# A change to a kernel

A Trainium2 kernel in raw Bass. Each change is traced through the code before it is run; then its result is given, and at the end why.

## The inputs

From the reference program:

~~~python
D_MODEL = 1024
BATCH = 1
SEQ = 512
DEPTH = 2
N_MIXERS = 2
N_MLA_LAYERS = (DEPTH + N_MIXERS - 1) // N_MIXERS
N_RNN_LAYERS = DEPTH // N_MIXERS
N_HEADS = 16
Q_LORA = 384
KV_LORA = 256
QK_NOPE = 64
QK_ROPE = 32
QK_HEAD = QK_NOPE + QK_ROPE
V_HEAD = 64
ROPE_THETA = 10000.0
Q_BLOCK = 128
D_RNN = D_MODEL
RNN_BLOCKS = 4
RNN_BW = D_RNN // RNN_BLOCKS
CONV_W = 4
LRU_C = 8.0
N_EXPERTS = 32
N_GROUPS = 8
EXPERTS_PER_GROUP = N_EXPERTS // N_GROUPS
TOP_K = 2
D_EXPERT = 512
MOE_BLOCK = 128
EPS = 1e-6
kernel_name = "hybrid_mla_rglru_grouped_moe_adaln"
~~~

The reference program's inputs, by name, type and shape:

~~~text
x: float32 [1, 512, 1024]
c: float32 [1, 1024]
positions: int32 [1, 512]
norm_mix: float32 [2, 1024]
norm_ffn: float32 [2, 1024]
w_ada: float32 [2, 1024, 6144]
b_ada: float32 [2, 6144]
mla_w_in: float32 [1, 1024, 672]
mla_q_a_norm: float32 [1, 384]
mla_kv_a_norm: float32 [1, 256]
mla_w_q_b: float32 [1, 384, 1536]
mla_w_kv_b: float32 [1, 256, 2048]
mla_q_norm: float32 [1, 96]
mla_k_norm: float32 [1, 96]
mla_w_o: float32 [1, 1024, 1024]
rnn_w_in: float32 [1, 1024, 2048]
rnn_conv_w: float32 [1, 4, 1024]
rnn_conv_b: float32 [1, 1024]
rnn_lam_f: float32 [1, 1024]
rnn_w_rf: float32 [1, 4, 256, 256]
rnn_b_rf: float32 [1, 1024]
rnn_w_if: float32 [1, 4, 256, 256]
rnn_b_if: float32 [1, 1024]
rnn_lam_b: float32 [1, 1024]
rnn_w_rb: float32 [1, 4, 256, 256]
rnn_b_rb: float32 [1, 1024]
rnn_w_ib: float32 [1, 4, 256, 256]
rnn_b_ib: float32 [1, 1024]
rnn_w_o: float32 [1, 1024, 1024]
w_router: float32 [1024, 32]
router_bias: float32 [32]
moe_w_gu: float32 [2, 32, 1024, 1024]
moe_w_dn: float32 [2, 32, 512, 1024]
~~~

## The kernel

This version passes the check below. Parts that the changes do not touch are left out, as marked.

~~~python
from contextlib import ExitStack
import numpy as np
import concourse.bass as bass
from concourse import mybir
P = 128
F32 = mybir.dt.float32
I32 = mybir.dt.int32
ALU = mybir.AluOpType
ACT = mybir.ActivationFunctionType
AX = mybir.AxisListType
D = 1024
SEQ = 512
KT = D // P
TT = SEQ // P
# ... lines 15 to 71 left out
VROW = {}
# ... lines 73 to 80 left out
STAGES = {}
# ... lines 82 to 84 left out
    STAGES[name] = len(OWNER)
# ... lines 86 to 119 left out
_stage("norm2", "AD" * 4)
_stage("xb0", "DD")
for _b in range(NBLK):
    _stage(f"gate_r{_b}", "AA")
    if _b < NBLK - 1:
        _stage(f"xb{_b + 1}", "DD")
# ... lines 126 to 129 left out
def before_in_bank(g):
    return max((n for n in range(g) if BANK[n] == BANK[g]), default=-1)
# ... lines 132 to 134 left out
def trunk(nc, x, c, positions, norm_mix, norm_ffn, w_ada, b_ada, mla_w_in, mla_q_a_norm, mla_kv_a_norm,
# ... lines 136 to 139 left out
    with ctx:
# ... lines 141 to 152 left out
        x_tok = sb("x_tok", [P, TT, D])
        gate_bc = sb("gate_bc", [P, 2, D])
        ident = sb("ident", [P, P])
        ones = sb("ones", [P, P])
        before = sb("before", [P, P])
# ... lines 158 to 172 left out
        ss = sb("ss", [P, TT])
        std = sb("std", [P, TT])
        rstd = sb("rstd", [P, TT])
        eps = sb("eps", [P, 1])
# ... lines 177 to 270 left out
        xn_rnn = view(arena, 10240, TT, D)
# ... lines 272 to 306 left out
        acc1 = acc1 + [acc1_last]
        xn_moe = view(arena, 12288, TT, D)
        xg = view(arena, 12288, 2, D)
        xgT = view(arena, 14336, 2, KT, P)
        yo = view(arena, 16384, 4, QD)
        hsil = view(arena, 17408, 2, QF)
        hmid = view(arena, 17664, 2, QF)
        hmidT = view(arena, 17920, 2, P)
        y_pair = [view(t, 0, 2, 2 * D) for t in ring_dn]
        lam_c = sb("lam_c", [P, 2, KT])
        first_s = sb("first_s", [P, 4])
        S = {}
        for name in (
                "x_in", "c_in", "rows_in", "misc_in", "brow_in", "pool_const", "mrow_set", "mrow_in", "c_ready", "ada_in0", "ada_in1",
                "ada_in2", "ada_in3", "cols_made", "ffn_in", "more_pe", "more_pool",
                "ada_used", "unit", "a_free", "d_free", "dve_order", "act_order", "pool_order", "pool_step", "cols_set",
                "mod_ready", "resid_ready", "ss_ready", "rstd_ready", "xn_ready", "w_in_in", "w_qb_in", "w_kvb_in",
# ... lines 324 to 330 stand in the diff
                "stage_in2", "stage_used", "acc1_zero", "acc1_bias", "y_in0", "y_in1", "y_in2", "y_in3", "ov_done", "out_done",
                "wx_in", "wg_in", "wr_in", "xc_ready", "gz_ready", "gs_ready", "gelu_ready", "t_ready", "rc_ready", "st_ready",
                "y_ready", "lam_abs", "lam_exp"):
            S[name] = ctx.enter_context(nc.semaphore(name))
        OV = [{n: ctx.enter_context(nc.semaphore(f"more{l}_{n}")) for n in (
            "w_in", "idx", "gathered", "xT_made", "xT_ready", "gu_done", "sil", "hmid", "hmidT",
            "dn_done", "yo", "scattered")} for l in range(2)]
        block = ctx.enter_context(nc.Block())
        def bank(g):
            return ps[:, BANK[g], :]
        def chunk(u, k):
            return slice(k, D, KT) if u else slice(k * P, (k + 1) * P)
        def counts(value):
            return not (isinstance(value, int) and value <= 0)
        def emptied(g):
            who, n = evacuated(g)
            return S["a_free" if who == "A" else "d_free"], n
        def last_of(name, count):
            return {OWNER[g]: g for g in range(STAGES[name], STAGES[name] + count)}.values()
# ... lines 350 to 353 left out
            def then(ins):
                n[0] += 1
                ins.then_inc(S[name], 1)
                eng.wait_ge(S[name], n[0])
# ... lines 358 to 360 left out
        NORM_XN = (xn_mla, xn_moe, xn_rnn, xn_moe)
# ... lines 362 to 385 left out
        def _(sp):
# ... lines 387 to 395 left out
            sp.dma_start(x_tok[:, :, :], x[0].rearrange("(i p) d -> p i d", p=P)).then_inc(S["x_in"], 16)
# ... lines 397 to 420 left out
            for l in range(2):
                if l == 0:
# ... lines 423 to 438 left out
                    sp.wait_ge(S["cond_saved"], 16 * TILES)
                    sp.dma_start(GU[2].rearrange("p k n -> p (k n)"), gu_rows(l, 2)).then_inc(S["gu_in2"], 16)
                    sp.dma_start(DN[2].rearrange("p k n -> p (k n)"), dn_rows(l, 2)).then_inc(S["dn_in2"], 16)
                else:
                    sp.dma_start(w_o, rnn_w_o[0].rearrange("(k p) n -> p k n", p=P)).then_inc(S["w_o_in"], 16)
                    for b in range(1, NBLK):
                        sp.wait_ge(S["unit"], STAGES[f"xb{b - 1}"] + 2)
# ... lines 446 to 466 left out
                sp.wait_ge(S["order_ready"], l + 1)
# ... lines 468 to 493 left out
            for i in range(TT):
                sp.wait_ge(S["resid_ready"], 3 * TT + i + 1)
                sp.dma_start(out_rows[i], x_tok[:, i, :]).then_inc(S["out_done"], 16)
            sp.wait_ge(S["out_done"], 16 * TT)
        @block.gpsimd
        def _(pool):
# ... lines 500 to 502 left out
            then(g.memset(ident[:, :], 0.0))
            then(g.memset(ones[:, :], 1.0))
            then(g.memset(pick[:, :, :], 0.0))
            then(g.affine_select(out=ident[:, :], in_=ident[:, :], compare_op=ALU.not_equal, fill=1.0, base=0,
# ... lines 507 to 529 left out
            g.memset(eps[:, :], EPS).then_inc(S["pool_const"], 1)
# ... lines 531 to 555 left out
            for l in range(2):
# ... lines 557 to 566 left out
                pool.wait_ge(S["xn_saved"], 16 * TT * (l + 1))
# ... lines 568 to 622 left out
        def _(pe):
            mm, tr = nc.tensor.matmul, nc.tensor.transpose
# ... lines 625 to 629 left out
            tr(bank(g)[:, 0:NVROW], vrows[:, :], ident[0:NVROW, 0:NVROW]).then_inc(S["unit"], 1)
            tr(bank(g + 1)[:, 0:48], brows[:, :], ident[0:48, 0:48]).then_inc(S["unit"], 1)
            tr(bank(g + 2)[:, 0:7], mrows[:, :], ident[0:7, 0:7]).then_inc(S["unit"], 1)
            def sum_columns(g, acc, dst0, u):
                for k in range(KT):
                    last = mm(bank(g)[:, dst0 + k:dst0 + k + 1], acc[:, chunk(u, k)], ones[:, 0:1],
# ... lines 636 to 643 left out
            def norm_transposes(u, ks=range(KT)):
                xn = NORM_XN[u]
                for k in ks:
                    g = STAGES[f"norm{u}"] + k
                    if before_in_bank(g) >= 0:
                        pe.wait_ge(*emptied(before_in_bank(g)))
                    for i in range(TT):
                        if k == 0:
                            pe.wait_ge(S["xn_ready"], 4 * u + i + 1)
                        last = tr(bank(g)[:, i * P:(i + 1) * P], xn[:, i, chunk(u, k)], ident[:, :])
                    last.then_inc(S["unit"], 1)
            def shift_logits(l):
                g = STAGES[f"shift{l}"]
                pe.wait_ge(*emptied(before_in_bank(g)))
                pe.wait_ge(S["route_ready"], l + 1)
                mm(bank(g)[:, 0:NE], ones[:, :], shift_sum, start=True, stop=True).then_inc(S["unit"], 1)
            def tile_transposed(l, i):
                pe.wait_ge(S["resid_ready"], 8 * l + i + 1)
                for part in range(2):
                    g = STAGES[f"tile{l}_{i}"] + part
                    pe.wait_ge(*emptied(before_in_bank(g)))
                    for k in range(4):
                        last = tr(bank(g)[:, k * P:(k + 1) * P], x_tok[:, i, chunk(1, 4 * part + k)], ident[:, :])
                    last.then_inc(S["unit"], 1)
            def tile_logits(l, i):
                g = STAGES[f"logits{l}_{i // (TT - 1)}"]
                if i in (0, TT - 1):
                    pe.wait_ge(*emptied(before_in_bank(g)))
                for part in range(2):
                    pe.wait_ge(*emptied(STAGES[f"tile{l}_{i}"] + part))
# ... lines 674 to 678 left out
            def route_beside(l, n):
# ... lines 680 to 685 left out
                if n == 2 * TT - 1:
                    tile_logits(l, TT - 2).then_inc(S["unit"], 1)
                    tile_transposed(l, TT - 1)
                    tile_logits(l, TT - 1).then_inc(S["unit"], 1)
                    g = STAGES[f"fold{l}"]
                    pe.wait_ge(*emptied(before_in_bank(g)))
                    for i in range(TT):
                        if i in (0, TT - 1):
                            pe.wait_ge(*emptied(STAGES[f"logits{l}_{i // (TT - 1)}"]))
# ... lines 695 to 697 left out
            def project_out(l, src):
                for i in range(TT):
                    for hf in range(2):
                        g = STAGES[f"proj{l}_{2 * i + hf}"]
                        pe.wait_ge(*emptied(before_in_bank(g)))
# ... lines 703 to 707 left out
            for last_unit in last_of("setup", 3):
                pe.wait_ge(*emptied(last_unit))
            pe.wait_ge(S["ada_used"], 2)
            sum_columns(2, gate_bc[:, 0, :], 0, 0)
            norm_transposes(0, range(KT - 1))
# ... lines 713 to 715 left out
            norm_transposes(0, range(KT - 1, KT))
            pe.wait_ge(S["w_in_in"], 16)
            def lat_tile(i):
                for hf, width in enumerate((HALF, LAT - HALF)):
                    g = STAGES[f"lat{i}"] + hf
                    pe.wait_ge(*emptied(before_in_bank(g)))
                    for k in range(KT):
                        if i == 0 and hf == 0:
                            pe.wait_ge(*emptied(STAGES["norm0"] + k))
# ... lines 725 to 727 left out
            def lat_transposes(i):
                for last_unit in last_of(f"lat{i}", 2):
                    pe.wait_ge(*emptied(last_unit))
                for part, chunks in enumerate((range(0, 3), range(3, 5))):
                    g = STAGES[f"latT{i}"] + part
                    pe.wait_ge(*emptied(before_in_bank(g)))
                    for n, ch in enumerate(chunks):
                        last = tr(bank(g)[:, n * P:(n + 1) * P], lat[:, i, ch * P:(ch + 1) * P], ident[:, :])
                    last.then_inc(S["unit"], 1)
            def q_tile(i):
                pe.wait_ge(*emptied(STAGES[f"latT{i}"]))
                for n in range(3):
                    g = STAGES[f"q{i}"] + n
                    pe.wait_ge(*emptied(before_in_bank(g)))
# ... lines 742 to 751 left out
            for n in range(2):
                g = STAGES["ffncols0"] + n
                pe.wait_ge(*emptied(before_in_bank(g)))
# ... lines 755 to 763 left out
            pe.wait_ge(*emptied(STAGES[f"latT{TT - 1}"] + 1))
            for n in range(4):
                for i in range(TT):
                    g = STAGES["kv"] + 4 * n + i
                    pe.wait_ge(*emptied(before_in_bank(g)))
# ... lines 769 to 772 left out
            for n in range(4):
                g = STAGES["gate0"] + n
                if before_in_bank(g) >= 0:
                    pe.wait_ge(*emptied(before_in_bank(g)))
                pe.wait_ge(S["ada_used"], 2 * (n // 2 + 5))
                sum_rows(g, gate_bc[:, n // 2, :], n // 2, n % 2).then_inc(S["unit"], 1)
            for last_unit in last_of("kv", 16):
                pe.wait_ge(*emptied(last_unit))
            for last_unit in last_of("gate0", 4):
                pe.wait_ge(*emptied(last_unit))
            def head_transposes(h):
# ... lines 784 to 788 left out
                for b, src in ((0, qn), (1, kn)):
                    for i in range(TT):
                        last = tr(ps[0:QK, b, i * P:(i + 1) * P], src[:, i, :], ident[:, :])
# ... lines 792 to 803 left out
            def pair_spread(it):
                pe.wait_ge(S["rrec_ready"], 2 * it)
                for qt in range(TT):
                    for hb in range(2):
                        last = mm(ps[hb * VH:(hb + 1) * VH, 0, qt * P:(qt + 1) * P],
                                  rrec[:, hb * TT + qt:hb * TT + qt + 1].to_broadcast([P, VH]), ident[:, :],
                                  start=True, stop=True)
                last.then_inc(S["spread_done"], 1)
            def head_step(it, p, last_pair=False, tail=False):
# ... lines 813 to 833 left out
                if not (isinstance(s, int) and (s < 3 or s >= NSTEP + 3)):
# ... lines 835 to 840 left out
                    for kt in range(TT):
                        last = tr(ps[:, 6, kt * P:(kt + 1) * P], probs[(p - 3) % 4][:, kt * P:(kt + 1) * P], ident[:, :])
# ... lines 843 to 850 left out
                head_step(H // 2 - 1, p, last_pair=True)
            for p in range(4):
                head_step(H // 2, p, tail=True)
            pe.wait_ge(S["o_done"], H // 2)
            pe.wait_ge(S["w_o_in"], 16)
            project_out(0, oT)
            def conditioning_rows():
                pe.wait_ge(S["stage_used"], 6 * KT)
                for n in range(3):
                    g = STAGES["cond1"] + n
                    pe.wait_ge(*emptied(before_in_bank(g)))
                    for s_ in range(TILES):
                        ch, hf = divmod(TILES * n + s_, 2)
                        last = mm(bank(g)[s_ * ROWS:(s_ + 1) * ROWS, :], ones[:, 0:ROWS],
                                  acc1[ch][:, hf * HALF:(hf + 1) * HALF], start=True, stop=True)
                    last.then_inc(S["unit"], 1)
# ... lines 867 to 875 stand in the diff
                            g = STAGES[f"{name}{b}"] + m
# ... lines 877 to 882 stand in the diff
                    channels("xb", 0, w_xb, "wx_in")
                    for b in range(NBLK):
                        channels("gate_r", b, w_gt, "wg_in")
                        if b < NBLK - 1:
                            channels("xb", b + 1, w_xb, "wx_in")
                        pe.wait_ge(S["wr_in"], 64 * (b + 1))
                        pe.wait_ge(S["xc_ready"], b + 1)
                        for n in range(8):
                            mat, m = divmod(n, 2)
                            g = STAGES[f"rg{b}"] + n
                            if before_in_bank(g) >= 0:
                                pe.wait_ge(*emptied(before_in_bank(g)))
                            for k in range(2):
                                last = mm(bank(g), w_rg[:, 2 * mat + k, m * P:(m + 1) * P], xc_[b % 2][:, k, :],
                                          start=(k == 0), stop=(k == 1))
                            last.then_inc(S["unit"], 1)
# ... lines 899 to 901 left out
                    for ks in (range(ready), range(ready, KT)):
                        if ks[0]:
                            pe.wait_ge(S["y_ready"], NBLK)
                        for n in range(2 * TT):
                            i, hf = divmod(n, 2)
                            g = STAGES[f"proj1_{n}"]
                            if ks[0] == 0:
                                pe.wait_ge(*emptied(before_in_bank(g)))
# ... lines 910 to 915 left out
                pe.wait_ge(S["chosen_ready"], l + 1)
                g = STAGES[f"rank{l}"]
                for n in range(2):
                    pe.wait_ge(*emptied(before_in_bank(g + n)))
# ... lines 920 to 923 left out
                pe.wait_ge(S["pre_ready"], l + 1)
                mm(bank(g)[:, 0:NE], ones[:, :], chosen_sums[:, 3, 0:NE], start=True, stop=True).then_inc(S["unit"], 1)
                mm(later, ones[:, :], chosen_sums[:, 0:TT - 1, 0:NE], start=False, stop=True).then_inc(S["unit"], 1)
                for n in range(2):
                    pe.wait_ge(*emptied(STAGES[f"logits{l}_{n}"]))
                pe.wait_ge(S["hot01_ready"], TT * (l + 1))
                for k in range(KT):
                    for i in range(TT):
                        last = mm(ps[:, k // 4, (k % 4) * P:(k % 4 + 1) * P], x_tok[:, i, chunk(1, k)], hot01[:, i, :],
                                  start=(i == 0), stop=(i == TT - 1))
                last.then_inc(S["xT_made"], 1)
                def slots_products():
                    g = STAGES[f"slots{l}"]
                    for n in range(2):
                        pe.wait_ge(*emptied(before_in_bank(g + n)))
                    for n in range(2 * TT):
                        pe.wait_ge(S["hot_ready"], 2 * TT * l + n + 1)
# ... lines 941 to 943 left out
                    pe.wait_ge(S["hot_wt_ready"], l + 1)
# ... lines 945 to 948 left out
                pe.wait_ge(*emptied(STAGES[f"fold{l}"]))
                pe.wait_ge(*emptied(STAGES[f"rank{l}"]))
                if l == 0:
                    for last_unit in last_of("cond1", 3):
                        pe.wait_ge(*emptied(last_unit))
                base = NB * l
                def rows_transposed(t):
# ... lines 956 to 959 left out
                    for k in range(KT):
                        last = tr(ps[:, k // 4, (k % 4) * P:(k % 4 + 1) * P], xg[:, t % 2, chunk(1, k)],
                                  ident[:, :])
# ... lines 963 to 987 left out
                def more_blocks():
# ... lines 989 to 991 left out
                    with pe.Fori(0, MAX_EXTRA // GROUP) as group:
                        with pe.If(n_more > group * GROUP):
                            with pe.Fori(group * GROUP, group * GROUP + GROUP) as u:
                                pe.wait_ge(o["gathered"], u * 16 + 16)
                                for k in range(KT):
                                    last = tr(ps[:, k // 4, (k % 4) * P:(k % 4 + 1) * P], xg[:, MORE_SET, chunk(1, k)], ident[:, :])
# ... lines 998 to 1037 left out
        def _(act):
# ... lines 1039 to 1066 left out
            def rms_stats(u):
                xn = NORM_XN[u]
                for i in range(TT):
                    if u == 0:
                        act.wait_ge(S["x_in"], 16)
                    else:
                        act.wait_ge(S["resid_ready"], 4 * (u - 1) + i + 1)
                    last = A(xn[:, i, :], x_tok[:, i, :], ACT.Square, accum_out=ss[:, i:i + 1])
                then(last)
                A(std[:, :], ss[:, :], ACT.Sqrt, bias=eps[:, :], scale=1.0 / D).then_inc(S["ss_ready"], 1)
            def modulated(u):
                act.wait_ge(S["mod_ready"], u + 1)
                for k, g in mine(f"norm{u}", KT, "A"):
                    act.wait_ge(S["unit"], g + 1)
                    A(hT[:, k, :], bank(g), ACT.Identity, scale=scale_col[:, u, k:k + 1],
                      bias=shift_col[:, u, k:k + 1]).then_inc(S["a_free"], 1)
            rms_stats(0)
            act.wait_ge(S["rstd_ready"], 1)
            for i in range(TT):
                A(xn_mla[:, i, :], x_tok[:, i, :], ACT.Copy, scale=rstd[:, i:i + 1]).then_inc(S["xn_ready"], 1)
            modulated(0)
            def latT_out(i):
                g = STAGES[f"latT{i}"]
                act.wait_ge(S["unit"], g + 1)
                for ch in range(3):
                    last = A(latT[:, ch, i * P:(i + 1) * P], bank(g)[:, ch * P:(ch + 1) * P], ACT.Copy,
                             scale=mcols[:, ch:ch + 1])
                last.then_inc(S["a_free"], 1)
            def head_squares(n, out, in_):
                if counts(n - 1):
                    act.wait_ge(S["sq_used"], n - 1)
                A(out, in_, ACT.Square).then_inc(S["sq_ready"], 1)
            def q_tile_out(i):
                act.wait_ge(S["lat_scaled"], i + 1)
                g = STAGES[f"q{i}"]
                for n in range(3):
                    act.wait_ge(S["unit"], g + n + 1)
                    A(q_flat[:, (3 * i + n) * HALF:(3 * i + n + 1) * HALF], bank(g + n), ACT.Copy,
                      scale=lat_r[:, 0, i:i + 1]).then_inc(S["a_free"], 1)
                act.wait_ge(S["a_free"], evacuated(g + 2)[1])
                head_squares(i, sq_tmp[:, i % 2, :], q_flat[:, i * H * QK:(i + 1) * H * QK])
            for i in range(TT):
                g = STAGES[f"lat{i}"]
                act.wait_ge(S["unit"], g + 1)
                A(lat[:, i, 0:HALF], bank(g), ACT.Copy).then_inc(S["a_free"], 1)
                act.wait_ge(*emptied(g))
                act.wait_ge(*emptied(g + 1))
                then(A(lat_sq_tmp, lat[:, i, 0:QL], ACT.Square, accum_out=lat_ss[:, 0, i:i + 1]))
                then(A(lat_sq_tmp[:, 0:KVL], lat[:, i, QL:QL + KVL], ACT.Square, accum_out=lat_ss[:, 1, i:i + 1]))
                A(lat_r[:, 0, i:i + 1], lat_ss[:, 0, i:i + 1], ACT.Sqrt, bias=eps[:, :], scale=1.0 / QL)
                A(lat_r[:, 1, i:i + 1], lat_ss[:, 1, i:i + 1], ACT.Sqrt, bias=eps[:, :], scale=1.0 / KVL
# ... lines 1118 to 1120 left out
                if i == 1:
# ... lines 1122 to 1124 left out
                    A(lam_t[:, 1, :], lam_t[:, 0, :], ACT.Exp, scale=-1.0).then_inc(S["lam_exp"], 1)
# ... lines 1126 to 1129 left out
            def rk_std(n):
                act.wait_ge(S["qk_var"], n + 2)
                A(rk[:, :, 4 * n:4 * n + 4], rk[:, :, 4 * n:4 * n + 4], ACT.Sqrt, bias=eps[:, :], scale=1.0 / QK
                  ).then_inc(S["qk_std"], 1)
            for n in range(4):
                for i in range(TT):
                    g = STAGES["kv"] + 4 * n + i
                    act.wait_ge(S["unit"], g + 1)
                    A(kv_tok[:, i, 4 * n:4 * n + 4, :].rearrange("p h d -> p (h d)"), bank(g), ACT.Copy,
                      scale=lat_r[:, 1, i:i + 1]).then_inc(S["a_free"], 1)
# ... lines 1140 to 1142 left out
                if n == 0:
                    act.wait_ge(S["qk_var"], 1)
                    A(rq, rq, ACT.Sqrt, bias=eps[:, :], scale=1.0 / QK).then_inc(S["qk_std"], 1)
# ... lines 1146 to 1148 left out
            def q_out(h, hb):
                act.wait_ge(S["qkT_made"], h + 1)
                A(qT[0:QK, hb, :], ps[0:QK, 0, :], ACT.Copy, scale=q_gain[0:QK, :]).then_inc(S["qT_ready"], 1)
            def head_step(it, p, last_pair=False, tail=False):
                s = it * 8 + p
                if p % 2 == 1 and not (isinstance(s, int) and (s < 3 or s >= NSTEP + 3)):
# ... lines 1155 to 1158 left out
                    A(probsT[:, hb, :, qt * P:(qt + 1) * P], ps[:, 6, :].rearrange("p (a b) -> p a b", a=TT), ACT.Copy
                      ).then_inc(S["pT_a"], 1)
                if not tail:
# ... lines 1162 to 1168 left out
                    A(probs[p % 4], ps[:, 2 + p % 4, :], ACT.Exp, bias=nmax[:, p % 4:p % 4 + 1],
                      accum_out=rsum[:, p:p + 1]).then_inc(S["p_ready"], 1)
                if p == (3 if tail else 4) and counts(it):
                    act.wait_ge(S["spread_done"], it)
                    A(oT[:, at(it - 1), :].rearrange("p o q -> p (o q)"), ps[:, 0, :], ACT.Copy).then_inc(S["spread_out"], 1)
                if p % 4 == 2 and not tail and not (last_pair and p == 6):
                    q_out(it * 2 + p // 4 + 1, (p // 4 + 1) % 2)
            act.wait_ge(S["cols_set"], 1)
            q_out(0, 0)
            for p in range(8):
                head_step(0, p)
            with act.Fori(1, H // 2 - 1) as it:
                for p in range(8):
                    head_step(it, p)
            for p in range(8):
                head_step(H // 2 - 1, p, last_pair=True)
            for p in range(4):
# ... lines 1186 to 1192 stand in the diff
                            act.wait_ge(S["y_ready"], b - 1)
                        for m, g in mine(f"gate_r{b}", 2, "A"):
                            act.wait_ge(S["unit"], g + 1)
                            A(gate_[b % 2][:, m, :], bank(g), ACT.Copy).then_inc(S["a_free"], 1)
                        act.wait_ge(S["gz_ready"], b + 1)
                        A(gtmp, gtmp, ACT.Sigmoid, scale=GELU_SCALE).then_inc(S["gs_ready"], 1)
                        if counts(b):
                            act.wait_ge(S["y_ready"], b)
                        for n in range(8):
                            mat, m = divmod(n, 2)
                            g = STAGES[f"rg{b}"] + n
                            act.wait_ge(S["unit"], g + 1)
                            col = VROW[("b_rf", "b_if", "b_rb", "b_ib")[mat]] + 2 * b + m
                            dst = (r_s, i_s)[mat % 2][:, (mat // 2) * 2 + m, :]
                            last = A(dst, bank(g), ACT.Sigmoid, bias=vcols[:, col:col + 1])
                            last.then_inc(S["a_free"], 1)
                        act.wait_ge(S["a_free"], evacuated(STAGES[f"rg{b}"] + 7)[1])
                        for dr in range(2):
                            for m in range(2):
                                last = A(t_s[:, dr * 2 + m, :], r_s[:, dr * 2 + m, :], ACT.Tanh,
                                         scale=lam_c[:, dr, 2 * b + m:2 * b + m + 1])
                        last.then_inc(S["t_ready"], 1)
                        act.wait_ge(S["t_ready"], b + 1)
                        act.wait_ge(S["rc_ready"], b + 1)
                        A(t_s, t_s, ACT.Sqrt).then_inc(S["st_ready"], 1)
                def root(i):
                    act.wait_ge(S["resid_ready"], 8 * l + i + 1)
                    then(A(xn_moe[:, i, :], x_tok[:, i, :], ACT.Square, accum_out=ss[:, i:i + 1]))
                    A(std[:, i:i + 1], ss[:, i:i + 1], ACT.Sqrt, bias=eps[:, :], scale=1.0 / D).then_inc(S["std_ready"], 1)
                def tile_out(i):
                    for part, g in mine(f"tile{l}_{i}", 2, "A"):
                        act.wait_ge(S["unit"], g + 1)
                        A(xT[:, i % 2, part * HALF:(part + 1) * HALF], bank(g), ACT.Copy).then_inc(S["a_free"], 1)
# ... lines 1226 to 1232 stand in the diff
                A(shift_bc, bank(g)[:, 0:NE], ACT.Copy).then_inc(S["a_free"], 1)
                for i in range(TT):
                    if i == TT - 1:
                        g = STAGES[f"logits{l}_0"]
                        act.wait_ge(S["unit"], g + 1)
                        A(lgT[:, 0:(TT - 1) * P], bank(g)[:, 0:(TT - 1) * P], ACT.Copy).then_inc(S["a_free"], 1)
                    root(i)
                    tile_out(i)
                    rows_saved(i)
                act.wait_ge(S["d_free"], evacuated(STAGES[f"fold{l}"])[1])
                A(scores.rearrange("p i e -> p (i e)"), scores.rearrange("p i e -> p (i e)"), ACT.Sigmoid
                  ).then_inc(S["scores_ready"], 1)
                if l == 0:
                    for n, g in mine("cond1", 3, "A"):
                        act.wait_ge(S["unit"], g + 1)
                        A(cond_rows[:, n, :], bank(g), ACT.Copy).then_inc(S["a_free"], 1)
                    act.wait_ge(S["a_free"], evacuated(STAGES["cond1"] + 2)[1])
                    by_tile = cond_dram.rearrange("(n s) c -> s n c", s=TILES)
                    for s_ in range(TILES):
                        act.dma_start(by_tile[s_:s_ + 1], cond_rows[s_ * ROWS:s_ * ROWS + 1, :, :]
                                      ).then_inc(S["cond_saved"], 16)
                base = NB * l
                u = 2 * l + 1
                def rows_out(t):
# ... lines 1257 to 1259 left out
                    for k in range(4):
                        last = A(xgT[:, t % 2, k, :], ps[:, 0, k * P:(k + 1) * P], ACT.Identity,
                                 scale=scale_col[:, u, k:k + 1], bias=shift_col[:, u, k:k + 1])
                    last.then_inc(S["xT_a"], 1)
                rows_out(0)
                def conditioning_in():
                    act.wait_ge(S["cond_saved"], 16 * TILES)
                    chunk_of = lambda ch: cond_dram[2 * ch:2 * ch + 2, :].rearrange("h c -> (h c)")
                    act.dma_start(shift_col[:, 3, :], chunk_of(3).rearrange("(p k) -> p k", k=KT)).then_inc(S["cond_in"], 16)
                    act.dma_start(scale_col[:, 3, :], chunk_of(4).rearrange("(p k) -> p k", k=KT)).then_inc(S["cond_in"], 16)
                    act.dma_start(gate_bc[:, 0, :], chunk_of(2).partition_broadcast(P)).then_inc(S["cond_in"], 16)
                    for s_ in range(TILES):
                        part = slice(s_ * ROWS, (s_ + 1) * ROWS)
                        act.dma_start(gate_bc[part, 1, QD:2 * QD],
                                      chunk_of(5)[s_ * QD:(s_ + 1) * QD].partition_broadcast(ROWS)
                                      ).then_inc(S["cond_in"], 16)
                    act.dma_start(shift_col[:, 2, :], chunk_of(0).rearrange("(p k) -> p k", k=KT)).then_inc(S["cond_in"], 16)
                    act.dma_start(scale_col[:, 2, :], chunk_of(1).rearrange("(p k) -> p k", k=KT)).then_inc(S["cond_in"], 16)
                def more_blocks():
# ... lines 1279 to 1282 left out
                    with act.Fori(0, MAX_EXTRA // GROUP) as group:
                        with act.If(n_more > group * GROUP):
                            with act.Fori(group * GROUP, group * GROUP + GROUP) as ub:
                                act.wait_ge(o["xT_made"], ub + 1)
                                for k in range(KT):
                                    last = A(xgT[:, MORE_SET, k, :], ps[:, k // 4, (k % 4) * P:(k % 4 + 1) * P], ACT.Identity,
                                             scale=scale_col[:, u, k:k + 1], bias=shift_col[:, u, k:k + 1])
# ... lines 1290 to 1306 left out
        def _(dve):
# ... lines 1308 to 1325 left out
            def shift_out(u, g, col0, bias):
                dve.wait_ge(S["unit"], g + 1)
                src = bank(g)[:, col0:col0 + KT]
                if bias is None:
                    return v.tensor_copy(shift_col[:, u, :], src)
                return v.tensor_tensor(shift_col[:, u, :], src, bias, ALU.add)
            def scale_out(u, g, col0, bias):
# ... lines 1333 to 1335 left out
                if bias is not None:
                    then(v.tensor_tensor(scale_col[:, u, :], src, bias, ALU.add))
# ... lines 1338 to 1349 left out
            ada_half(0)
            ada_half(1)
            for n, (dst, width) in enumerate(((vcols, NVROW), (bcols, 48), (mcols, 7))):
                g = STAGES["setup"] + n
                dve.wait_ge(S["unit"], g + 1)
                v.tensor_copy(dst[:, :], bank(g)[:, 0:width]).then_inc(S["d_free"], 1)
            dve.wait_ge(S["d_free"], 3)
            dve.wait_ge(S["ss_ready"], 1)
            v.reciprocal(rstd[:, :], std[:, :]).then_inc(S["rstd_ready"], 1)
            ada_half(2)
            ada_half(3)
            dve.wait_ge(S["cols_made"], 1)
            v.tensor_tensor(shift_col[:, 0, :], ps[:, 2, 0:KT], bcols[:, CHUNKS[0] * KT:(CHUNKS[0] + 1) * KT], ALU.add)
            then(v.tensor_tensor(scale_col[:, 0, :], ps[:, 2, KT:2 * KT], bcols[:, CHUNKS[1] * KT:(CHUNKS[1] + 1) * KT],
                                 ALU.add))
            v.scalar_tensor_tensor(out=scale_col[:, 0, :], in0=scale_col[:, 0, :], scalar=1.0,
# ... lines 1366 to 1378 stand in the diff
                    v.tensor_scalar(hT[:, k, :], bank(g), scale_col[:, u, k:k + 1], shift_col[:, u, k:k + 1],
                                    ALU.mult, ALU.add).then_inc(S["d_free"], 1)
            modulated(0)
            for dr, name in enumerate(("lam_f", "lam_b")):
                lam = vcols[:, VROW[name]:VROW[name] + KT]
                part = slice(dr * KT, (dr + 1) * KT)
                then(v.tensor_scalar(lam_t[:, 2, part], lam, -1.0, 0.0, ALU.mult, ALU.max))
                then(v.tensor_scalar(lam_t[:, 3, part], lam, 0.0, None, ALU.max))
                then(v.tensor_tensor(lam_t[:, 0, part], lam_t[:, 2, part], lam_t[:, 3, part], ALU.add))
            v.tensor_copy(q_gain[0:QK, :], mcols[0:QK, 5:6]).then_inc(S["lam_abs"], 1)
            dve.wait_ge(S["lam_abs"], 1)
            v.tensor_scalar(q_gain[0:QK, :], q_gain[0:QK, :], float(QK) ** -0.5, None, ALU.mult
                            ).then_inc(S["cols_set"], 1)
            def lat_tile_out(i):
                g = STAGES[f"lat{i}"] + 1
                dve.wait_ge(S["unit"], g + 1)
                v.tensor_copy(k_pe_raw[:, i, :], bank(g)[:, LAT - ROPE - HALF:LAT - HALF])
                v.tensor_copy(lat[:, i, HALF:LAT], bank(g)[:, 0:LAT - HALF]).then_inc(S["d_free"], 1)
            def lat_scale(i):
                dve.wait_ge(S["lat_stat"], i + 1)
                v.reciprocal(lat_r[:, :, i], lat_r[:, :, i]).then_inc(S["lat_scaled"], 1)
# ... lines 1400 to 1479 left out
            v.reciprocal(rq, rq).then_inc(S["rope_done"], 1)
            for n in range(4):
# ... lines 1482 to 1489 left out
                v.reciprocal(group, group).then_inc(S["rope_done"], 1)
# ... lines 1491 to 1510 left out
            def head_step(it, p, last_pair=False, tail=False):
# ... lines 1512 to 1516 left out
                if p % 4 == 2 and not (isinstance(s, int) and s < 6):
# ... lines 1518 to 1521 left out
                    v.reciprocal(rrec[:, r * TT:(r + 1) * TT], rsum[:, r * TT:(r + 1) * TT]
# ... lines 1523 to 1554 left out
            then(v.reciprocal(z, z))
# ... lines 1556 to 1558 left out
            for odd in (13, 11, 9, 7, 5, 3, 1):
                then(v.tensor_tensor(ser, ser, z2, ALU.mult))
                then(v.tensor_scalar(ser, ser, 1.0 / odd, None, ALU.add))
            then(v.tensor_tensor(ser, ser, z, ALU.mult))
            then(v.scalar_tensor_tensor(out=ser, in0=ser, scalar=2.0, in1=lam_t[:, 2, :], op0=ALU.mult, op1=ALU.add))
            then(v.tensor_scalar(ser, ser, LRU_C / 2, None, ALU.mult))
            def route_weights(l):
                u = 2 * l + 1
                dve.wait_ge(S["mod_ready"], u + 1)
                dve.wait_ge(S["router_in"], 16)
                if l == 0:
                    v.tensor_reduce(folder, ident.rearrange("p (s e) -> p e s", s=TILES), AX.X, ALU.add)
                per_k = lambda t: t.rearrange("p (k o) -> p k o", o=1).to_broadcast([P, KT, NE])
                v.tensor_tensor(w_route, router_w[:, :, :], per_k(scale_col[:, u, :]), ALU.mult)
                then(v.tensor_tensor(w_shift, router_w[:, :, :], per_k(shift_col[:, u, :]), ALU.mult))
                v.tensor_reduce(shift_sum, w_shift.rearrange("p k e -> p e k"), AX.X, ALU.add
                                ).then_inc(S["route_ready"], 1)
# ... lines 1576 to 1581 stand in the diff
                v.tensor_copy(xT[:, i % 2, HALF:2 * HALF], bank(g)).then_inc(S["d_free"], 1)
            def logits_out(l):
                g = STAGES[f"logits{l}_1"]
                dve.wait_ge(S["unit"], g + 1)
                v.tensor_copy(lgT[:, (TT - 1) * P:SEQ], bank(g)[:, (TT - 1) * P:SEQ]).then_inc(S["d_free"], 1)
                g = STAGES[f"fold{l}"]
                dve.wait_ge(S["unit"], g + 1)
                dve.wait_ge(S["rstd_ready"], TT * (l + 1) + 1)
                dve.wait_ge(S["a_free"], evacuated(STAGES[f"shift{l}"])[1])
                for i in range(TT):
                    last = v.scalar_tensor_tensor(out=scores[:, i, :], in0=bank(g)[:, i * NE:(i + 1) * NE],
                                                  scalar=rstd[:, i:i + 1], in1=shift_bc, op0=ALU.mult, op1=ALU.add)
                last.then_inc(S["d_free"], 1)
            def residual(l):
                if l == 0:
                    dve.wait_ge(S["acc1_bias"], 48)
                for i in range(TT):
                    for hf in range(2):
                        if l == 0:
                            for j in range(3):
                                ada_row(KT + 2 * i + hf, j, 3 + j)
                        if hf and i:
                            inverse_root(l, i - 1)
                        if 2 * i + hf == 2 * TT - 1:
                            tile_out(l, TT - 2)
                        g = STAGES[f"proj{l}_{2 * i + hf}"]
                        part = slice(hf * HALF, (hf + 1) * HALF)
                        dve.wait_ge(S["unit"], g + 1)
                        v.tensor_tensor(prod[:, hf, :], bank(g), gate_bc[:, 0, part], ALU.mult
                                        ).then_inc(S["d_free"], 1)
                        dve.wait_ge(S["d_free"], evacuated(g)[1])
                        ins = v.tensor_tensor(x_tok[:, i, part], x_tok[:, i, part], prod[:, hf, :], ALU.add)
# ... lines 1614 to 1620 stand in the diff
                    then(v.memset(xb_pad[:, :, pad - 1:pad], 0.0))
                    def convolution(b):
                        xc = xc_[b % 2]
                        if counts(b - 1):
                            dve.wait_ge(S["unit"], STAGES[f"rg{b - 2}"] + 8)
                        if counts(b):
                            dve.wait_ge(S["xc_ready"], b)
                        for m, g in mine(f"xb{b}", 2, "D"):
                            dve.wait_ge(S["unit"], g + 1)
                            v.tensor_copy(xb_pad[:, m, 2:2 + SEQ], bank(g)).then_inc(S["d_free"], 1)
                        dve.wait_ge(S["d_free"], evacuated(STAGES[f"xb{b}"] + 1)[1])
                        for tap in range(4):
                            for m in range(2):
                                ch = 2 * b + m
                                w = vcols[:, VROW["conv_w"] + tap * KT + ch:VROW["conv_w"] + tap * KT + ch + 1]
                                src = xb_pad[:, m, tap:tap + SEQ]
                                if tap == 0:
                                    bias = vcols[:, VROW["conv_b"] + ch:VROW["conv_b"] + ch + 1]
                                    ins = v.tensor_scalar(xc[:, m, :], src, w, bias, ALU.mult, ALU.add)
# ... lines 1640 to 1646 left out
                    for b in range(NBLK):
# ... lines 1648 to 1653 left out
                        then(v.reciprocal(rc_s, rc_s))
# ... lines 1655 to 1708 left out
                dve.wait_ge(S["scores_ready"], l + 1)
# ... lines 1710 to 1732 left out
                dve.wait_ge(S["xn_saved"], 16 * TT * (l + 1))
# ... lines 1734 to 1739 left out
                v.tensor_tensor(chosen[:, :, :], one1, one2, ALU.add).then_inc(S["chosen_ready"], 1)
                dve.wait_ge(S["chosen_ready"], l + 1)
                then(v.tensor_tensor(chosen_sums[:, 1, 0:NE], chosen[:, 0, :], chosen[:, 1, :], ALU.add))
                then(v.tensor_tensor(chosen_sums[:, 2, 0:NE], chosen_sums[:, 1, 0:NE], chosen[:, 2, :], ALU.add))
                v.tensor_tensor(chosen_sums[:, 3, 0:NE], chosen_sums[:, 2, 0:NE], chosen[:, 3, :], ALU.add
                                ).then_inc(S["pre_ready"], 1)
# ... lines 1746 to 1750 left out
                for i in range(TT):
                    for e in range(2):
                        ins = v.tensor_scalar(hot01[:, i, e * 2 * ROWS:(e + 1) * 2 * ROWS], col_id[:, 1:2 * ROWS + 1],
                                              key01[:, i, e:e + 1], rstd[:, i:i + 1], ALU.is_equal, ALU.mult)
                    ins.then_inc(S["hot01_ready"], 1)
# ... lines 1756 to 1762 left out
                then(v.reciprocal(den[:, 0:TT], den[:, 0:TT]))
# ... lines 1764 to 1779 left out
                v.tensor_copy(order_i[0:NE, :], ord_f[0:NE, NE:NE + 1]).then_inc(S["order_ready"], 1)
# ... lines 1781 to 1821 left out
                for n in range(2 * TT):
                    v.tensor_scalar(hot_row[:, n, :], row_id[:, :], row8[:, n:n + 1], val[:, n:n + 1],
                                    ALU.is_equal, ALU.mult)
                    v.tensor_scalar(hot_col[:, n, :], col_id[:, :], col8[:, n:n + 1], None, ALU.is_equal
                                    ).then_inc(S["hot_ready"], 1)
# ... lines 1827 to 1839 left out
                ins.then_inc(S["hot_wt_ready"], 1)
# ... lines 1841 to 1851 left out
                def conditioning_set():
                    dve.wait_ge(S["cond_in"], 16 * (5 + TILES))
# ... lines 1854 to 1879 left out
                        down_out(n - 1)
                        more_blocks()
                    if n == TILES:
                        down_out(n - 1)
                        rows_out(1)
                    if l == 0 and n == 3 * TILES:
                        conditioning_set()
                    if n % TILES == TILES - 1 and n >= TILES and n // TILES + 1 < NU:
                        rows_out(n // TILES + 1)
                    if n >= 2:
                        hmid_out(n)
                    if n not in (0, TILES, MORE_BLOCK + 1):
                        down_out(n - 1)
                down_out(NB - 1)
                for i in range(TT):
                    dve.wait_ge(S[f"y_in{i}"], 16 * (l + 1))
# ... lines 1896 to 1901 stand in the diff
        'rnn_b_ib', 'rnn_w_o', 'w_router', 'router_bias', 'moe_w_gu', 'moe_w_dn']
_OUTS = [((1, 512, 1024), 'float32')]
def kernel(**inputs):
    import numpy as _np
    import concourse.bacc as _bacc
    from concourse import mybir as _mybir
    from concourse.bass_utils import run_bass_kernel_spmd as _run
    nc = _bacc.Bacc("TRN2", target_bir_lowering=False, num_devices=1)
    arrays, args = {}, []
    for name in _INS:
        a = _np.ascontiguousarray(inputs[name])
        arrays[f"in_{name}_dram"] = a
        args.append(nc.dram_tensor(f"in_{name}_dram", a.shape, _mybir.dt.from_np(a.dtype), kind="ExternalInput").ap())
    for i, (shape, dtype) in enumerate(_OUTS):
        dt = _mybir.dt.from_np(_np.dtype(dtype))
        args.append(nc.dram_tensor(f"out_{i}_dram", shape, dt, kind="ExternalOutput").ap())
# ... lines 1918 to 1921 left out
~~~

## The check

Each version is built for the chip and then run in the instruction-level simulator with its race detector on. The run must end, and the outputs must be finite and agree with the reference within bounds. A version can fail by a data race, a semaphore race, a deadlock, NaN or inf, wrong values, a read of memory that it has not written, or a refusal by the build. The simulator fills memory that was never written with NaN and refuses most reads of bytes that still belong to an earlier tile.

## Change 1, to the kernel above

~~~diff
--- before.py
+++ after.py
@@ -324,7 +324,7 @@
                 "w_o_in", "angle_ready", "trig_ready", "ropeq_done", "lat_stat", "lat_scaled", "sq_ready", "sq_used", "qk_var",
                 "qk_std", "rope_done", "qkn_ready", "qkT_made", "qT_ready", "kT_ready", "s_ready", "nmax_ready",
                 "p_ready", "spread_done", "spread_out", "pT_made", "pT_a", "pT_d", "pv_done", "rrec_ready", "o_done", "router_in",
-                "scores_ready", "route_ready", "pre_ready", "hot01_ready", "std_ready", "cond_saved", "cond_in", "chosen_ready", "order_ready", "hot_ready", "hot_wt_ready", "xn_saved",
+                "scores_ready", "route_ready", "pre_ready", "hot01_ready", "std_ready", "mix_std", "mix_rstd", "mix_a", "mix_d", "cond_saved", "cond_in", "chosen_ready", "order_ready", "hot_ready", "hot_wt_ready", "xn_saved",
                 "slots_ready", "more_ready", "xg_clear", "gathered0", "gathered1", "scattered0",
                 "scattered1", "scattered2", "scattered3", "gu_in0", "gu_in1", "gu_in2", "dn_in0", "dn_in1", "dn_in2", "gu_done", "dn_done", "xT_made",
                 "xT_a", "xT_d", "sil_ready", "hmid_ready", "hmidT_ready", "yo_ready", "stage_in0", "stage_in1",
@@ -867,9 +867,15 @@
             conditioning_rows()
             for l in range(2):
                 if l == 1:
-                    norm_transposes(2)
-                    for last_unit in last_of("norm2", 8):
-                        pe.wait_ge(*emptied(last_unit))
+                    for i in range(TT):
+                        pe.wait_ge(S["mix_a" if i < 2 else "mix_d"], i % 2 + 1)
+                        for k in range(KT):
+                            g = STAGES["norm2"] + k
+                            if i == 0:
+                                pe.wait_ge(*emptied(before_in_bank(g)))
+                            last = tr(bank(g)[:, i * P:(i + 1) * P], xn_rnn[:, i, chunk(1, k)], ident[:, :])
+                            if i == TT - 1:
+                                last.then_inc(S["unit"], 1)
                     def channels(name, b, w, w_sem):
                         pe.wait_ge(S[w_sem], 16 * (b + 1))
                         for m in range(2):
@@ -877,6 +883,8 @@
                             if before_in_bank(g) >= 0:
                                 pe.wait_ge(*emptied(before_in_bank(g)))
                             for k in range(KT):
+                                if name == "xb" and b == 0 and m == 0:
+                                    pe.wait_ge(*emptied(STAGES["norm2"] + k))
                                 last = mm(bank(g), w[:, k, m * P:(m + 1) * P], hT[:, k, :],
                                           start=(k == 0), stop=(k == KT - 1))
                             last.then_inc(S["unit"], 1)
@@ -1186,7 +1194,19 @@
                 head_step(H // 2, p, tail=True)
             for l in range(2):
                 if l == 1:
-                    rms_stats(2)
+                    def mix_root(i):
+                        act.wait_ge(S["resid_ready"], TT + i + 1)
+                        then(A(xn_rnn[:, i, :], x_tok[:, i, :], ACT.Square, accum_out=ss[:, i:i + 1]))
+                        A(std[:, i:i + 1], ss[:, i:i + 1], ACT.Sqrt, bias=eps[:, :], scale=1.0 / D).then_inc(S["mix_std"], 1)
+                    def mix_rows(i):
+                        act.wait_ge(S["mix_rstd"], i + 1)
+                        A(xn_rnn[:, i, :], x_tok[:, i, :], ACT.Copy, scale=rstd[:, i:i + 1]).then_inc(S["mix_a"], 1)
+                    mix_root(0)
+                    mix_root(1)
+                    mix_rows(0)
+                    mix_root(2)
+                    mix_rows(1)
+                    mix_root(3)
                     modulated(2)
                     for b in range(NBLK):
                         if counts(b - 1):
@@ -1226,7 +1246,7 @@
                 def rows_saved(i):
                     act.wait_ge(S["rstd_ready"], TT * l + i + 2)
                     A(xn_moe[:, i, :], x_tok[:, i, :], ACT.Copy, scale=rstd[:, i:i + 1]).then_inc(S["xn_ready"], 1)
-                    act.wait_ge(S["xn_ready"], 4 * (2 * l + 1) + i + 1)
+                    act.wait_ge(S["xn_ready"], 4 * (l + 1) + i + 1)
                     act.dma_start(xn_dram[i * P:(i + 1) * P, :], xn_moe[:, i, :]).then_inc(S["xn_saved"], 16)
                 g = STAGES[f"shift{l}"]
                 act.wait_ge(S["unit"], g + 1)
@@ -1366,13 +1386,6 @@
                                    in1=vcols[:, VROW["norm_mix"]:VROW["norm_mix"] + KT], op0=ALU.add, op1=ALU.mult
                                    ).then_inc(S["mod_ready"], 1)
             dve.wait_ge(S["mod_ready"], 1)
-            def normalise(u):
-                xn = NORM_XN[u]
-                dve.wait_ge(S["ss_ready"], u // 2 + 1)
-                then(v.reciprocal(rstd[:, :], std[:, :]))
-                for i in range(TT):
-                    v.tensor_scalar(xn[:, i, :], x_tok[:, i, :], rstd[:, i:i + 1], None, ALU.mult
-                                    ).then_inc(S["xn_ready"], 1)
             def modulated(u):
                 for k, g in mine(f"norm{u}", KT, "D"):
                     dve.wait_ge(S["unit"], g + 1)
@@ -1576,6 +1589,9 @@
             def inverse_root(l, i):
                 dve.wait_ge(S["std_ready"], TT * l + i + 1)
                 v.reciprocal(rstd[:, i:i + 1], std[:, i:i + 1]).then_inc(S["rstd_ready"], 1)
+            def mix_inverse(i):
+                dve.wait_ge(S["mix_std"], i + 1)
+                v.reciprocal(rstd[:, i:i + 1], std[:, i:i + 1]).then_inc(S["mix_rstd"], 1)
             def tile_out(l, i):
                 (_, g), = mine(f"tile{l}_{i}", 2, "D")
                 dve.wait_ge(S["unit"], g + 1)
@@ -1614,7 +1630,11 @@
                     ins.then_inc(S["resid_ready"], 1)
             for l in range(2):
                 if l == 1:
-                    normalise(2)
+                    for i in (2, 3):
+                        mix_inverse(i)
+                        dve.wait_ge(S["mix_rstd"], i + 1)
+                        v.tensor_scalar(xn_rnn[:, i, :], x_tok[:, i, :], rstd[:, i:i + 1], None, ALU.mult
+                                        ).then_inc(S["mix_d"], 1)
                     modulated(2)
                     dve.wait_ge(S["unit"], STAGES["norm2"] + 8)
                     then(v.memset(xb_pad[:, :, 0:2], 0.0))
@@ -1896,6 +1916,8 @@
                     y = y_pair[i // 2][:, i % 2, :]
                     then(v.tensor_tensor(x_tok[:, i, :], x_tok[:, i, :], y[:, 0:D], ALU.add))
                     v.tensor_tensor(x_tok[:, i, :], x_tok[:, i, :], y[:, D:2 * D], ALU.add).then_inc(S["resid_ready"], 1)
+                    if l == 0 and 0 < i < TT - 1:
+                        mix_inverse(i - 1)
 _INS = ['x', 'c', 'positions', 'norm_mix', 'norm_ffn', 'w_ada', 'b_ada', 'mla_w_in', 'mla_q_a_norm', 'mla_kv_a_norm',
         'mla_w_q_b', 'mla_w_kv_b', 'mla_q_norm', 'mla_k_norm', 'mla_w_o', 'rnn_w_in', 'rnn_conv_w', 'rnn_conv_b',
         'rnn_lam_f', 'rnn_w_rf', 'rnn_b_rf', 'rnn_w_if', 'rnn_b_if', 'rnn_lam_b', 'rnn_w_rb', 'rnn_b_rb', 'rnn_w_ib',
~~~

### Trace

1. The hunks, in order.
- Names: four new semaphores, `mix_std`, `mix_rstd`, `mix_a`, `mix_d`.
- PE l=1: `norm_transposes(2)` and the eight-unit wait go; a tile-outer loop over the `norm2` banks reads `xn_rnn`.
- PE `channels`: for `xb` b=0 m=0, one wait per k before reading `hT[:, k, :]`.
- ACT l=1: `rms_stats(2)` is replaced by `mix_root`/`mix_rows` on `ss`, `std`, `xn_rnn`.
- ACT `rows_saved`: the `xn_ready` threshold changes.
- DVE: `normalise` is removed and `mix_inverse` is added on `std`, `rstd`.
- DVE l=1: tiles 2 and 3 are inverted and scaled, incrementing `mix_d`.
- DVE end of l=0: `mix_inverse(i - 1)` for i = 1, 2.

2. Semaphore supply. The printed `S` names after the change come to 126, and `OV` adds 2 × 12 = 24, so 150. The Trainium skill's overview gives 256 per core. Four more fit, barring a large reservation that nothing printed shows.

3. `resid_ready` values. `residual(0)` gives 1..4, the final adds of l=0 give 5..8, `residual(1)` 9..12, the last 13..16. `mix_root(i)` waits `TT + i + 1` = 5, 6, 7, 8, which are the finished rows of l=0. No new increment touches this semaphore, so `3 * TT + i + 1` on sp still holds.

4. Can ACT and DVE block each other? DVE at i=0 gives resid 5. At i=1 it gives 6, then `mix_inverse(0)` waits `mix_std` 1, which needs only resid 5. At i=2 it gives 7, then `mix_inverse(1)` waits `mix_std` 2, which needs resid 6. ACT runs root 0, root 1, then rows 0 on `mix_rstd` 1. Root 2 needs resid 7, given before `mix_inverse(1)`. Rows 1 needs `mix_rstd` 2, and root 3 needs resid 8. At i=3 the guard `0 < i < TT - 1` is false, so DVE gives 8 unblocked. In l=1, `mix_inverse(2)` waits `mix_std` 3 and `mix_inverse(3)` waits 4. Neither needs anything later on DVE, so there is no cycle.

5. `mix_rstd` is incremented by DVE alone: 1, 2 in l=0, then 3, 4. DVE waits `i + 1` = 3 and 4 straight after each reciprocal, so the pointer scalar `rstd[:, i:i + 1]` is fresh. This matters because the Trainium skill's VectorE page says the DRAIN does not make a same-engine read-after-write safe. The wait covers it.

6. ACT data. Square with `accum_out=ss[:, i:i + 1]` sits inside `then`, which waits for completion before Sqrt reads that column. Columns differ between roots. `mix_rows(i)` overwrites `xn_rnn[:, i, :]`, whose Square was already waited for. DVE overwrites tiles 2 and 3 after `mix_std` 3 and 4, which follow the waited Squares. `x_tok[:, 2, :]` written by DVE is read by DVE after `mix_std` 3, which ACT reached only after resid 7; tile 3 likewise through resid 8.

7. Old readers of `std` and `rstd`. The l=0 `inverse_root` reads of `std` precede `rstd_ready`, on which ACT `rows_saved` waits, so the new Sqrt is behind them. The l=0 ACT reads of `rstd` precede its `mix_std` increments. In l=1, `root(i)` waits resid 9 + i, after DVE's last mix work; `inverse_root(1, i)` waits `std_ready`, after ACT's `mix_rows`. Both directions are ordered.

8. Arena. `xn_rnn` spans 10240 to 14336 and overlaps `xg` (12288 to 14336) and the front of `xn_moe`. Does an earlier write open? The old `rms_stats(2)` waited `4 * (u - 1) + i + 1` = 5 + i before its Square into the same tile, exactly the new first-write threshold. New later writes go to the same tile behind that Square, so no tile is overwritten sooner than before.

9. `xn_ready` after the removal. Tiles of u=0 give 1..4, `rows_saved` of l=0 gives 5..8, and l=1 now gives 9..12. `4 * (l + 1) + i + 1` is 5 + i and 9 + i: correct, and no longer mixed with DVE increments. `rstd_ready` never received an increment from `normalise`, so `TT * l + i + 2` stands. `ss_ready` ends at 1, and its only printed remaining wait is for 1. A wait in a left-out line cannot be checked.

10. PE thresholds. i=0: `mix_a` 1; i=1: `mix_a` 2; i=2: `mix_d` 1; i=3: `mix_d` 2. Each semaphore has one incrementing engine, and each increment follows the write of the tile that is then read.

11. Tile-outer order needs eight open banks. Do two `norm2` stages share one? If so, the i=0 wait on `emptied(before_in_bank(g))` would name a `norm2` stage not yet produced, a deadlock. The body of `_stage` is left out. Printed lines give evidence: `_stage("norm2", "AD" * 4)` passes no bank. The norm0 code stops at `range(KT - 1)`, with the last chunk held back, while `ps[:, 2, ...]` holds column sums. With setup on 0, 1, 2 and a rotation of eight, norm0 takes 3, 4, 5, 6, 7, 0, 1 and then 2, which fits that split. Eight consecutive default stages then take eight distinct banks.

12. Unstaged PSUM use in the l=0 expert part. The first `norm2` write follows `mix_a` 1, hence ACT's earlier reads, and `mix_rstd` 1, which DVE gives after `down_out(NB - 1)`. The Trainium skill's PSUM page says ScalarE and VectorE queues are strict FIFO, so their earlier bank reads are past. Staged readers are covered by the i=0 waits.

13. Does interleaving across banks lose data? A transpose writes a disjoint 128-column slice and nothing accumulates. The PSUM page calls four packed transposes fine because nothing accumulates, and says that only written bits are cleared, not data. `unit` rises only at i=3, in order k=0..7, eight increments as before. When ACT or DVE reads bank k, PE writes only later banks, so no collision arises.

14. `xb0`. For m=0 each k waits `emptied(norm2 + k)` before `hT[:, k, :]`; after k=7 all eight are met, so m=1, `gate_r0` and later blocks follow in PE order. `before_in_bank` still guards each output bank. The waits inside one accumulation group issue nothing into that bank. `xb_pad` memset still waits `unit` for `norm2` + 8.

15. Next overwriters. `residual(1)` writes `x_tok` after projection units, which follow PE's `mix_a` waits, so the `mix_rows` reads are behind. ACT's `modulated(2)` still waits `mod_ready` 3, set by unchanged code. On DVE, `conditioning_set` is followed by `then` waits in the final adds, so its column writes are complete before `modulated(2)`.

16. Weighing. No fault appears in the counts, operand orders or waits. The riskiest new access is the tile-outer transposing into eight open banks; it is closed by `pe.wait_ge(*emptied(before_in_bank(g)))` at i=0 together with the eight-bank rotation, which is inferred. A left-out wait on `ss_ready` or `xn_ready` is the other residue. The forecast is a pass.

Verdict before the run: it passes the check (chance of passing: 90 in 100).

### Result

The version passed the check. It also gave the right result on a Trainium2 chip.

## Why change 1 passed

A near version failed with a semaphore race:

~~~text
SemaphoreRace: DVE (I-14511) increments semaphore 130:xn_ready from 10 to 11 and is not ordered after PE (I-7764)'s wait for it >= 10, which can be met by Activation (I-12483) (incremented it to 10) and also by this update: on hardware the wait may pass after either.
~~~

From that version to this one:

~~~diff
--- before.py
+++ after.py
@@ -325,5 +325,5 @@
                 "qk_std", "rope_done", "qkn_ready", "qkT_made", "qT_ready", "kT_ready", "s_ready", "nmax_ready",
                 "p_ready", "spread_done", "spread_out", "pT_made", "pT_a", "pT_d", "pv_done", "rrec_ready", "o_done", "router_in",
-                "scores_ready", "route_ready", "pre_ready", "hot01_ready", "std_ready", "mix_std", "mix_rstd", "cond_saved", "cond_in", "chosen_ready", "order_ready", "hot_ready", "hot_wt_ready", "xn_saved",
+                "scores_ready", "route_ready", "pre_ready", "hot01_ready", "std_ready", "mix_std", "mix_rstd", "mix_a", "mix_d", "cond_saved", "cond_in", "chosen_ready", "order_ready", "hot_ready", "hot_wt_ready", "xn_saved",
                 "slots_ready", "more_ready", "xg_clear", "gathered0", "gathered1", "scattered0",
                 "scattered1", "scattered2", "scattered3", "gu_in0", "gu_in1", "gu_in2", "dn_in0", "dn_in1", "dn_in2", "gu_done", "dn_done", "xT_made",
@@ -869,5 +869,5 @@
                 if l == 1:
                     for i in range(TT):
-                        pe.wait_ge(S["xn_ready"], 4 * 2 + i + 1)
+                        pe.wait_ge(S["mix_a" if i < 2 else "mix_d"], i % 2 + 1)
                         for k in range(KT):
                             g = STAGES["norm2"] + k
@@ -1201,5 +1201,5 @@
                     def mix_rows(i):
                         act.wait_ge(S["mix_rstd"], i + 1)
-                        A(xn_rnn[:, i, :], x_tok[:, i, :], ACT.Copy, scale=rstd[:, i:i + 1]).then_inc(S["xn_ready"], 1)
+                        A(xn_rnn[:, i, :], x_tok[:, i, :], ACT.Copy, scale=rstd[:, i:i + 1]).then_inc(S["mix_a"], 1)
                     mix_root(0)
                     mix_root(1)
@@ -1247,5 +1247,5 @@
                     act.wait_ge(S["rstd_ready"], TT * l + i + 2)
                     A(xn_moe[:, i, :], x_tok[:, i, :], ACT.Copy, scale=rstd[:, i:i + 1]).then_inc(S["xn_ready"], 1)
-                    act.wait_ge(S["xn_ready"], 4 * (2 * l + 1) + i + 1)
+                    act.wait_ge(S["xn_ready"], 4 * (l + 1) + i + 1)
                     act.dma_start(xn_dram[i * P:(i + 1) * P, :], xn_moe[:, i, :]).then_inc(S["xn_saved"], 16)
                 g = STAGES[f"shift{l}"]
@@ -1635,5 +1635,5 @@
                         dve.wait_ge(S["mix_rstd"], i + 1)
                         v.tensor_scalar(xn_rnn[:, i, :], x_tok[:, i, :], rstd[:, i:i + 1], None, ALU.mult
-                                        ).then_inc(S["xn_ready"], 1)
+                                        ).then_inc(S["mix_d"], 1)
                     modulated(2)
                     dve.wait_ge(S["unit"], STAGES["norm2"] + 8)
~~~

The easiest place to break is the hand-over of the four `xn_rnn` tiles to PE. ACT scales tiles 0 and 1, DVE tiles 2 and 3. ACT issues `mix_root(2)` before `mix_rows(1)`, so DVE can get `mix_std` 3, invert and scale tile 2 while `mix_rows(1)` is still outstanding. Nothing orders the two writes, nor DVE's tile 2 behind PE's wait for tile 1.

In the near version both engines incremented `xn_ready`, and PE waited `4 * 2 + i + 1`. Its wait for 10 meant tile 1. The message says ACT's update to 10 can meet it, and that DVE's update, printed as 10 to 11, can meet it too. On hardware PE could then transpose a tile 1 not yet written.

`pe.wait_ge(S["mix_a" if i < 2 else "mix_d"], i % 2 + 1)` prevents this. Each semaphore has one incrementing engine and counts 1, 2 in tile order, so each wait names one write. The message reports a breach of the rule that, where all increments are 1 as here, an update which a wait does not count must be ordered after the wait or after the updates it counts.

With the mixer's four increments off `xn_ready`, layer 1's rows make 9 to 12, so `rows_saved` rightly waits `4 * (l + 1) + i + 1`. The old threshold, 13 to 16, would never be met (not run).

The trace in hindsight. The forecast was right. Step 10 decided it, with step 9 for the recount; neither spelled out that DVE's tile 2 can overtake ACT's tile 1.

Step 13 is false in "PE writes only later banks": once `norm2` chunk 0 is emptied, PE may also write `xb0`'s output bank while later `norm2` banks are read. `before_in_bank` guards that bank.

Step 2's 126 + 24 = 150 recounts right. The message's number 130 for the 31st name makes a base of 100 likely, so 250 of 256.

Step 11's bank rotation was inferred, since `_stage` is left out; the pass settles that no cycle arises there. It also settles step 9's doubt about unseen waits that would hang, and step 2's doubt about supply.

To carry over. When tiles formerly made by one engine are split between two, check that each consumer wait counts a semaphore only one of them increments, or that each increment it does not count is ordered after the wait or after the increments it counts, and recount every later threshold on the semaphore they left.
